# A change to a kernel

A Trainium2 kernel in raw Bass. Each change is traced through the code before it is run; then its result is given, and at the end why.

## The inputs

From the reference program:

~~~python
D_MODEL = 1024
BATCH = 1
SEQ = 512
DEPTH = 2
CTX_LEN = 256
GRID_W = 64
D_MIX = D_MODEL
W_ATTN = D_MIX // 4
W_FOURIER = D_MIX // 4
W_CONV = D_MIX // 4
W_POOL = D_MIX // 4
HEAD_DIM = 64
N_Q_HEADS = W_ATTN // HEAD_DIM
N_KV_HEADS = 2
Q_PER_KV = N_Q_HEADS // N_KV_HEADS
N_FOURIER_HEADS = 4
FOURIER_HEAD_DIM = W_FOURIER // N_FOURIER_HEADS
CONV_WIDTH = 31
POOL_WINDOWS = (2, 4, 8, 16)
POOL_GROUP = W_POOL // len(POOL_WINDOWS)
D_FF = -(-(8 * D_MODEL) // (3 * 256)) * 256
ROPE_THETA = 10000.0
Q_BLOCK = 128
EPS = 1e-6
ATTN_SCALE = HEAD_DIM ** -0.5
OFF_Q = 0
OFF_K = OFF_Q + N_Q_HEADS * HEAD_DIM
OFF_V = OFF_K + N_KV_HEADS * HEAD_DIM
OFF_F = OFF_V + N_KV_HEADS * HEAD_DIM
OFF_C = OFF_F + W_FOURIER
OFF_P = OFF_C + 2 * W_CONV
D_IN = OFF_P + W_POOL
RET_HEADS = 8
RET_DK = 64
RET_DV = 128
RET_CHUNK = 128
CONV_W = 1024
CONV_K = 3
MLA_HEADS = 8
MLA_NOPE = 128
MLA_ROPE = 64
MLA_DV = 128
Q_LORA = 384
KV_LORA = 256
ATTN_BLOCK = 128
ROPE_BASE = 10000.0
def setup_inputs(seed=0):
    out = dict(first_inputs(seed))
    for name, value in second_inputs(seed + 1).items():
        if name != "x":
            out[name + "_2"] = value
    return out
def setup_inputs(seed=0):
    import zlib
    import numpy as np
    out = dict(_drawn_inputs(seed))
    spreads = {}
    factors = {'g_norm1': 3.294,
     'q_norm_g': 8.0,
     'k_norm_g': 8.0,
     'conv_dw_b': 4.54,
     'conv_ln_g': 6.771,
     'conv_ln_b': 6.039,
     'pool_scale': 5.072,
     'post_norm_2': 3.716,
     'even_conv_b_2': 30.727,
     'ret_gn_2': 6.412,
     'q_a_norm_2': 8.0,
     'kv_a_norm_2': 4.925}
    for name, (base, spread) in spreads.items():
        noise = np.random.default_rng([zlib.crc32(name.encode()), seed]).standard_normal(out[name].shape)
        drawn = base * np.exp(spread * noise) if base else spread * noise
        out[name] = __import__('jax').numpy.asarray(drawn.astype(out[name].dtype))
    for name, factor in factors.items():
        out[name] = (out[name] * factor).astype(out[name].dtype)
    return out
~~~

## The kernel

This version passes the check below. Parts that the changes do not touch are left out, as marked.

~~~python
from contextlib import ExitStack
import numpy as np
import concourse.bass as bass
from concourse import mybir
F32 = mybir.dt.float32
F32R = mybir.dt.float32r
BF16 = mybir.dt.bfloat16
I32 = mybir.dt.int32
ALU = mybir.AluOpType
ACT = mybir.ActivationFunctionType
AX = mybir.AxisListType
P = 128
NX, NC = 512, 256
NT = NX + NC
DC = 8
QUARTER = (6, 5, 6, 5)
HID = max(QUARTER)
HN = 384
# ... lines 19 to 33 left out
        self.name, self.kc, self.n, self.j0, self.at = name, kc, n, j0, at
# ... lines 35 to 49 left out
GEMM = {g.name: g for g in GEMMS}
# ... lines 51 to 61 left out
    at = [0, 4, 9, 15, 20]
# ... lines 63 to 100 left out
    at = []
# ... lines 102 to 117 left out
        before = mod_before(k)
# ... lines 119 to 128 left out
        at = max([at, *out])
# ... lines 130 to 153 left out
    at = 0
# ... lines 155 to 169 left out
    at = 0
# ... lines 171 to 176 left out
def wait(eng, sem, value):
    if value > 0:
        eng.wait_ge(sem, value)
# ... lines 180 to 236 left out
def build_program(nc, d):
    stack = ExitStack()
    with stack:
# ... lines 240 to 243 left out
        def sb(name, width, dt=F32):
# ... lines 245 to 247 left out
        X = sb("resid", DC * NT)[:, :].rearrange("p (c t) -> p c t", c=DC)
        scratch_hi = top[0]
        XH = sb("operand_hi", DC * NT, F32R)[:, :].rearrange("p (c t) -> p c t", c=DC)
        scratch_lo = top[0]
        XL = sb("operand_lo", DC * NT, F32R)[:, :].rearrange("p (c t) -> p c t", c=DC)
# ... lines 253 to 260 left out
        stat = sb("stat", 32)
        rootT = sb("rootT", 24)
# ... lines 263 to 266 left out
        def pa(name):
            a, w = PAR[name]
            return par[:, a:a + w]
# ... lines 270 to 272 left out
        ident, ones = co("ident"), co("ones")
# ... lines 274 to 292 left out
        W = [sb(f"work{s}", NT) for s in range(8)]
# ... lines 294 to 333 left out
        Y = at("layer_y", 8 * NX, F32, region + 16 * NX * 4)[:, :].rearrange("p (c t) -> p c t", c=8)
# ... lines 335 to 337 left out
        ce_c, ce_u, ce_y, ce_s, ce_z = (at(n, NX + 2, F32, zone + i * 2112)
# ... lines 339 to 384 left out
        F, S = ps("prod0", 1024), ps("prod1", 2048)
        G = [F, S[:, 0:1024]]
        M0, M1, MM = S[:, 1024:2048], ps("misc1", 512), ps("misc2", 512)
        UB4 = M0[:, 0:HN], M0[:, 512:512 + HN], M1[:, 0:HN], MM[:, 0:HN]
        def sem(name):
            return stack.enter_context(nc.semaphore(name))
        ring_landed = [sem(f"ring_landed{s}") for s in range(RING)]
        panel_done = sem("panel_done")
        bank_free = [sem("bank_free0"), sem("bank_free1")]
# ... lines 394 to 408 left out
        sq_ready, sq_used, sd_ready, rs_ready = sem("sq_ready"), sem("sq_used"), sem("sd_ready"), sem("rs_ready")
        square_ready, square_added = sem("square_ready"), sem("square_added")
        t_ready, operand, operand_lo, odd_lo = sem("t_ready"), sem("operand"), sem("operand_lo"), sem("odd_lo")
        resid_ready = sem("resid_ready")
# ... lines 413 to 417 left out
        conv_tick, dve_step, act_step = sem("conv_tick"), sem("dve_step"), sem("act_step")
# ... lines 419 to 422 left out
            sem("pair_weighed"))
        mp_ready, rb_ready, turned, turn_copied = sem("mp_ready"), sem("rb_ready"), sem("turned"), sem("turn_copied")
        qk_normed, rope_done = sem("qk_normed"), sem("rope_done")
        swapped = [sem(f"swapped{s}") for s in range(2)]
        scores_ready, negmax_ready, exp_done = sem("scores_ready"), sem("negmax_ready"), sem("exp_done")
        probs_ready, probsT_ready, probsT_copied, pv_done = (
            sem("probs_ready"), sem("probsT_ready"), sem("probsT_copied"), sem("pv_done"))
        ln_sum, ln_centered, ln_scaled, ln_act, pool_ready = (
            sem("ln_sum"), sem("ln_centered"), sem("ln_scaled"), sem("ln_act"), sem("pool_ready"))
        decay_landed, ret_scores, ret_masked, ret_pv, ret_copied, ret_normed = (
            [sem(f"decay_landed{s}") for s in range(4)], sem("ret_scores"), sem("ret_masked"), sem("ret_pv"), sem("ret_copied"), sem("ret_normed"))
# ... lines 434 to 439 stand in the diff
            r = PLACE[what]
            eng.wait_ge(ring_landed[r % RING], 16 * (r // RING + 1))
        def freed(eng, j):
            eng.wait_ge(bank_free[BANK[j]], RANK[j])
        def last(name):
            return GEMM[name].j0 + GEMM[name].n - 1
        def win_width(l, p):
            return NT if l == 0 or p in (6, 7, 8) else NX
        def swap_tile(k):
            if k >= 16:
                return dprobs[2 + k % 2]
            if k >= 8:
                return X[:, 2 * (k % 2):2 * (k % 2) + 2, NX:NT]
# ... lines 453 to 465 left out
        def factor(name, c, s=0):
            if name == "eqk":
                return pa("pre")[:, c:c + 1]
            a = 16 * (name == "fin10") + 8 * s + c
            return afac[:, a:a + 1]
        def shift(name, c, s=0):
            m = 2 * ((24 if name == "fin10" else 0) + c) + s
            return pa("mod1")[:, m:m + 1]
        def shift_columns(name):
            m = 48 if name == "fin10" else 0
            return pa("mod1")[:, m:m + 2 * DC].rearrange("p (c s) -> p c s", s=2)
        def passed(eng, name, c):
            if c < DC - 1:
                eng.wait_ge(chunk_passed, (DC - 1) * AHEAD.index(name) + c + 1)
            else:
                eng.wait_ge(panel_done, NTH[GEMM[name].j0 + 1])
        def unit_bank(i, a):
            return G[i % 2][:, NX * a:NX * a + NX]
        def ret_bank(step, a):
# ... lines 485 to 490 stand in the diff
        @block.sync
        def _(sp):
            sp.dma_start(par[:, :], d["par"]).then_inc(par_landed, 16)
            for s in range(4):
                sp.dma_start(X[:, 2 * s:2 * s + 2, :], d["xt"][:, 2 * s:2 * s + 2, :]).then_inc(x_landed[s], 16)
            def slot(r):
                if r < RING:
                    return
                kind, i = ORDER[r - RING]
                if kind == "panel" and i in HALVED:
                    q = next(q for q in range(4) if i < GEMM[f"fout0{q}"].j0)
# ... lines 502 to 517 left out
            def load_own_mod(k):
                own = (k - MOD_RING) % 4 if k < MOD_WOUT else MOD_AT[k - MOD_WOUT][1]
                if k > MOD_WOUT:
# ... lines 521 to 529 left out
                    elif k == MOD_NEXT + 1:
                        sp.wait_ge(rope_done, 8)
                elif k == MOD_WOUT:
                    sp.wait_ge(rope_done, 4)
# ... lines 534 to 540 left out
            def swap(k, chunk, tile):
                wait(sp, rope_done, k - 1)
# ... lines 543 to 570 left out
            for kind, j in ORDER[2:]:
# ... lines 572 to 579 left out
                for l in range(2):
                    if j == GEMM[f"wout{l}"].j0 + 1:
                        sp.wait_ge(panel_done, NTH[last(f"win{l}")])
                        for tb in range(6 - 2 * l):
                            sp.dma_start(dft[tb][:, :], d["dftx"][tb] if tb < 4 else d["dftc"][tb - 4]).then_inc(dft_landed[tb], 16)
                if j == GEMM["wout0"].j0 + 3:
                    sp.wait_ge(operand_lo, OPS["mix0"] + mix_order(0)["pool", 1, 0] + 1)
# ... lines 587 to 600 left out
        def _(pool):
# ... lines 602 to 611 left out
            def block_lows(q, j):
                first = units_of(q)[0]
# ... lines 614 to 636 left out
        def _(pe):
            n = dict(sq=0, inst=0, rope=0, turn=0, added=0, direct=0, spread=0, fy=0)
            def panel(name, p, high, low, width, first, stop, order=range(DC), ready=None, signal=None):
# ... lines 640 to 642 left out
                if first == 0:
                    pe.wait_ge(lo_ready, NTH[j])
                    wait(pe, bank_free[b], RANK[j] - 1)
# ... lines 646 to 659 left out
            def big(name, high, low, width, ready=0, after=None, hidden=None, begin=0, panels=None):
                g = GEMM[name]
                def first_ready(k):
# ... lines 663 to 666 left out
                    else:
                        wait(pe, operand_lo, ready + k + 1)
# ... lines 669 to 684 left out
            def halves(q):
                a, b, c, d = UB4
                first, second = slice(0, HN), slice(HN, NT)
# ... lines 688 to 690 left out
                for u in units_of(q):
                    i0 = 7 * (u - units_of(q)[0])
                    for idx, (bank, (high, low)) in enumerate(steps):
# ... lines 694 to 699 left out
                        if idx == 0:
                            wait(pe, unit_copied, 3 * u)
                        elif idx == 1:
                            wait(pe, unit_sum, 4 * u)
# ... lines 704 to 710 left out
                        for k in range(4):
                            for t, (w, x) in enumerate(((wh, high), (wh, low), (wl, high))):
                                mm = pe.matmul(bank, w[:, k * P:(k + 1) * P], x[:, k, :], start=(idx in (0, 1, 3, 5) and k == 0 and t == 0),
                                               stop=(k == 3 and t == 2), skip_group_check=True)
                        mm.then_inc(unit_done, 1)
            def sum_squares(nchunks, width, sq_tiles, by_head=False, total=None, out=None, gap=0):
                out = MM if out is None else out
                h, nb = (2, width // P) if by_head else (1, width // P)
                sel = co("half") if by_head else ones[:, 0:1]
                wait(pe, sd_ready, n["inst"])
                if total is not None:
                    n["added"] += DC - 1
                    pe.wait_ge(square_added, n["added"])
                for c in range(nchunks):
                    if total is None:
                        n["direct"] += 1
                        pe.wait_ge(sq_ready, n["direct"])
                    square = sq_tiles[n["sq"] % 2] if total is None else total
                    for tb in range(nb):
                        t = tb * P + (gap if tb > 3 else 0)
                        mm = pe.matmul(out[:, h * tb:h * tb + h], square[:, t:t + P], sel,
                                       start=(c == 0 and tb == 0), stop=(c == nchunks - 1 and tb == nb - 1),
                                       skip_group_check=True)
                    mm.then_inc(sq_used, 1)
                    n["sq"] += 1
                n["inst"] += 1
# ... lines 737 to 749 stand in the diff
                wait(pe, rope_done, n["rope"])
                wait(pe, ret_copied, 8 if n["rope"] > 8 else 0)
                keep_busy(4 if total is not None else 0)
                sum_squares(nchunks, width, sq_tiles, by_head, total)
                keep_busy(3)
                spread_roots(width, sq_tiles, free)
                keep_busy(5 if width == NX else 8)
            def walk(name, width, total, sums_at, spread_at):
                wait(pe, rope_done, n["rope"])
                parts = ((0, 0, NX),) if name == "eqk" else ((0, 0, NX // 2), (NX, NX // 2, NX // 2 + 2))
                for i in range(DC + 1):
                    for p in range(2):
# ... lines 762 to 765 left out
                        if k == 0:
                            pe.wait_ge(lo_ready, NTH[j])
                            wait(pe, bank_free[b], RANK[j] - 1)
                        if p == 0:
                            pe.wait_ge(plain_low, DC * AHEAD.index(name) + k + 1)
                        for q, w, x in ((0, whi_of(j), XH), (1, whi_of(j), XL), (2, wlo_of(j), XH)):
# ... lines 772 to 778 left out
                    if i == sums_at:
                        sum_squares(1, width, W, total=total)
                    elif i == spread_at:
                        spread_roots(width, W)
# ... lines 783 to 790 left out
            def attention():
                def scores(i):
                    hp, qb = units2[i]
                    nk = P * (qb + 1)
                    wait(pe, exp_done, 2 * (i - 1))
# ... lines 796 to 803 left out
                def turn_probs(i):
                    for a in range(2):
                        pe.wait_ge(probs_ready, 2 * i + a + 1)
                        wait(pe, probsT_copied, 2 * (i - 1) + a + 1)
# ... lines 808 to 811 left out
                def weigh(hp):
                    for a in range(2):
                        pe.wait_ge(probsT_copied, 2 * (4 * hp + 3) + a + 1)
                        wait(pe, gated, 2 * (hp - 1) + a + 1 if hp else 0)
# ... lines 816 to 819 left out
                def oout(q, blocks):
                    h, j = q // 4, GEMM["oout"].j0 + q
                    pe.wait_ge(lo_ready, NTH[j])
                    for b in blocks:
                        for i in range(2):
                            k = 2 * (q % 4) + i
                            pe.wait_ge(operand_lo, OPS["attn"] + k + 1)
# ... lines 827 to 854 left out
            def mixers(l):
# ... lines 856 to 872 left out
                def between(i, c):
                    for step in BETWEEN[l].get((i, c), []):
                        kind = step[0]
                        if kind == "panel":
                            _, p, first, stop = step
                            panel(f"win{l}", p, xh, xl, win_width(l, p), first, stop)
                        elif kind == "ft":
                            tb = step[1]
# ... lines 881 to 890 left out
                        elif kind == "dft":
                            _, s, a, tb = step
# ... lines 893 to 896 left out
                            pe.wait_ge(dft_landed[tb], 16 * (l + 1))
# ... lines 898 to 954 left out
                def turn_probs(i, c):
                    at = chunk_base(l, i) + c
                    qb, first = pieces(pairs[i])[c]
# ... lines 958 to 964 left out
                def weigh(i, c):
                    h, q0, nq, k0, nk = pairs[i]
                    at = chunk_base(l, i) + c
                    qb, first = pieces(pairs[i])[c]
# ... lines 969 to 978 left out
                def wout(p, first, stop):
                    def ready(k):
                        if k in (0, 1):
                            pe.wait_ge(operand_lo, ops + mix_ops(l) - (0 if k else 2 - l))
# ... lines 983 to 986 left out
                pe.wait_ge(rope_done, n["rope"])
# ... lines 988 to 1005 left out
            def modulate(c):
                bank = (M1, MM)[c % 2]
                wait(pe, mod_read, c - 1)
# ... lines 1009 to 1021 left out
            def first_panels(p, k):
                panel("win0", p, xh, xl, NT, k, k + 1, ready=lambda k: pe.wait_ge(operand_lo, k + 1))
# ... lines 1024 to 1056 left out
            for l in range(2):
# ... lines 1058 to 1060 left out
                def qk_norm(p, l=l):
                    if 2 <= p - 3 <= 5:
                        sum_squares(1, win_width(l, p - 1), W, True)
                    if 2 <= p - 4 <= 5:
                        spread_roots(win_width(l, p - 2), W, lambda: wait(pe, qk_normed, 4 * l + p - 6))
# ... lines 1066 to 1087 left out
            def turn_value(name, j, half=None):
                freed(pe, j)
                turn((vfD if name == "ov" else vfE)[j % 2], NX // P, lambda: wait(pe, turn_copied, n["turn"] - (half is None)), half)
            def ret_scores_step(pair, step):
                if step == 0:
                    pe.wait_ge(rope_done, 8 + 2 * pair + 2)
                wait(pe, ret_masked, 3 * pair - (1 if step == 1 else 0) if step < 2 else 3 * pair + 1)
                if step == 1 and pair == 0:
                    pe.wait_ge(sd_ready, n["inst"])
# ... lines 1097 to 1103 left out
            def ret_weigh(h):
                pe.wait_ge(ret_masked, 3 * (h // 2) + 3)
                pe.wait_ge(turn_copied, 2 + h + 1)
                wait(pe, ret_copied, h)
                if h == 0:
                    pe.wait_ge(rope_done, 16)
                steps = [s for step in RET_STEPS for s in step]
                for q, (jb, c0, cn) in enumerate(steps):
                    mm = pe.matmul(M1[:, jb * P:NX], VE[:, jb, h * P:(h + 1) * P], scT[h % 2][:, c0:c0 + cn],
                                   start=(q == 0), stop=(q == 3))
                mm.then_inc(ret_pv, 1)
            def ev_after(p):
# ... lines 1116 to 1126 left out
                if p == 7:
                    pe.wait_ge(ret_masked, 11)
                    sum_squares(1, NX, W)
            def eg_after(p):
                if p == 0:
                    turn_value("ev", last("ev"), 0)
                if p < 2:
                    ret_weigh(6 + p)
                spread_roots(NX, W, lambda: pe.wait_ge(*((ret_normed, p) if p else (turn_copied, 10))))
                if p < 7:
                    sum_squares(1, NX, W)
            big("eqk", xh, xl, NX, ready=OPS["eqk"], begin=2)
            n["rope"] += 8
            big("ev", xh, xl, NX, after=ev_after)
            big("eg", xh, xl, NX, after=eg_after)
# ... lines 1142 to 1149 stand in the diff
                    sum_squares(3 - p // 2, NX, WL)
                elif p == 1:
                    spread_roots(NX, WL)
                elif p == 3:
                    spread_roots(NX, WL, lambda: pe.wait_ge(t_ready, 4 * DC + 8 + 8 + 3))
            big("ogate", xh, xl, NX, after=latent_norm)
            def turn_resid(p):
                if p not in (1, 5):
                    return
                h = p // 4
                if h == 0:
                    pe.wait_ge(operand_lo, OPS["latent"] + 5)
                    pe.wait_ge(rope_done, n["rope"])
                    pe.wait_ge(sd_ready, n["inst"])
                else:
                    pe.wait_ge(resid_copied, 4)
                for b in range(4):
                    for i in range(4):
                        mm = pe.transpose(token_bank(1, b)[:, P * i:P * i + P], X[:, 4 * h + i, P * b:P * b + P], ident)
# ... lines 1169 to 1171 left out
            n["rope"] += 5
# ... lines 1173 to 1175 left out
            turn_value("ov", last("ov"))
            pe.wait_ge(rope_done, n["rope"])
            attention()
        @block.scalar
        def _(act):
            n = dict(sq=0, added=0, inst=0, mp=0, t=0, turn=0, fy=0)
            eps = co("eps")
# ... lines 1183 to 1187 left out
            def stage(name, evac=None, after=None, norm_follows=False, panels=None):
                g = GEMM[name]
                for p in panels or range(g.n):
                    j, b = g.j0 + p, BANK[g.j0 + p]
                    act.wait_ge(panel_done, NTH[j])
                    if evac is not None:
                        evac(p, G[b], bank_free[b])
                    if name in AHEAD and p < 2:
                        if after is not None:
                            after(p)
                    elif name in BEFORE_AHEAD and p >= g.n - 3:
                        if p == g.n - 3:
                            for k in (2, 3, 4):
                                high(j + k)
                        after(p)
                        if p == g.n - 2:
                            high(j + 4)
                        if name == "wout1" and p == g.n - 2:
                            shift_parts("fin10")
                            for c in range(DC - 1):
                                act.wait_ge(wout_passed, c + 1)
                                plain_part("fin10", c)
                    elif norm_follows and p >= g.n - 2:
                        after(p)
                        if p == g.n - 2:
                            high(j + 2)
                    else:
                        if j + 2 not in THIRD:
                            high(j + 2)
                        if after is not None:
                            after(p)
            def shift_parts(name):
                act.wait_ge(factor_ready, AHEAD.index(name) + 1)
                nc.scalar.activation(XH[:, :, NX:NX + 2], shift_columns(name), ACT.Copy).then_inc(shift_high, 1)
            def plain_part(name, c):
                nc.scalar.activation(XH[:, c, 0:NX], X[:, c, 0:NX], ACT.Copy, scale=factor(name, c)).then_inc(plain_high, 1)
            def norm_behind(name, width):
# ... lines 1225 to 1228 left out
                act.wait_ge(rb_ready, n["inst"])
                nc.scalar.activation(root_copy[:, :], M0[:, 0:NX], ACT.Copy).then_inc(root_copied, 1)
                for c in range(DC):
                    u = unsplit(name, c)[:, 0:NX]
                    act.wait_ge(t_ready, n["t"] + 1)
# ... lines 1234 to 1241 left out
            def ctx_parts():
                for c in range(DC):
# ... lines 1244 to 1246 left out
                    nc.scalar.activation(u, u, ACT.Identity, bias=shift("win1", c, 1)).then_inc(ctx_high, 1)
            def operand_sum(dst, src):
                nc.scalar.activation(dst, src, ACT.Copy).then_inc(t_hi, 1)
            def half_weights(q, i):
                first = units_of(q)[0]
                u, idx = first + i // 7, i % 7
                j = unit_panel(q, u)
                if i >= 4:
                    act.wait_ge(unit_done, 7 * first + i - 3)
# ... lines 1256 to 1266 left out
            def halves(q):
                a, b, c, d = UB4
                first, count = units_of(q)[0], 7 * len(units_of(q))
                fout = GEMM[f"fout0{q}"].j0
                free = max(i for i in range(count) if (i + (q > 0)) % 4 < 2)
# ... lines 1272 to 1275 left out
                for u in units_of(q):
                    i0 = 7 * (u - first)
                    for idx in range(7):
                        act.wait_ge(unit_done, 7 * u + idx + 1)
                        if idx == 0:
                            if u == first and q:
                                act.wait_ge(mod_step, mods_done(max(MOD_WOUT + m for m, (j, own) in enumerate(MOD_AT) if own == 6 and j < fout)))
                            wait(act, half_ready, 2 * u - 2)
                            nc.scalar.activation(P1t[u % 2][:, :], a, ACT.Copy).then_inc(unit_copied, 1)
                        elif idx == 2:
                            wait(act, h_lo, CHUNKS[0, q] + unit_chunk(q, u))
# ... lines 1287 to 1310 left out
            def rms(sources, width, Wt, ready):
                for c, src in enumerate(sources):
                    ready(c)
                    wait(act, sq_used, n["sq"] - 1)
                    nc.scalar.activation(Wt[n["sq"] % 2][:, 0:width], src, ACT.Square).then_inc(sq_ready, 1)
                    n["sq"] += 1
            def square(c, src, width, tile, total, ready):
                ready(c)
                if c > 1:
                    act.wait_ge(square_added, n["added"])
                nc.scalar.activation((total if c == 0 else tile)[:, 0:width], src, ACT.Square).then_inc(square_ready, 1)
                n["added"] += c > 0
                n["sq"] += c == DC - 1
            def root(width, dim, heads=1, source=None, load=False):
                source = MM if source is None else source
                if load:
                    nc.scalar.activation(scrap[:, 0:1], eps, ACT.Sqrt)
                act.wait_ge(sq_used, n["sq"])
                wait(act, rs_ready, n["inst"] - 1)
                k, a = heads * width // P, 12 * (n["inst"] % 2)
                nc.scalar.activation(rootT[:, a:a + k], source[:, 0:k], ACT.Sqrt, bias=eps,
                                     scale=1.0 / dim).then_inc(sd_ready, 1)
                n["inst"] += 1
# ... lines 1334 to 1337 left out
            def norm_mod(l, which, width):
# ... lines 1339 to 1342 left out
                for c in range(DC):
                    act.wait_ge(t_ready, n["t"] + 1)
                    n["t"] += 1
                    for dst in (XH[:, c, :], unsplit(name, c))[:1 + c % 2]:
                        for s, (t0, tn) in enumerate([s for s in SEGS if s[0] < width]):
                            m = 2 * ((24 if which else 0) + c) + s
                            ins = nc.scalar.activation(dst[:, t0:t0 + tn], unsplit(name, c)[:, t0:t0 + tn], ACT.Identity,
                                                       bias=pa(f"mod{l}")[:, m:m + 1])
# ... lines 1351 to 1357 left out
            def first_norm():
                def norm_high(c):
                    act.wait_ge(t_ready, c + 1)
                    for s, (t0, tn) in enumerate(SEGS):
                        ins = nc.scalar.activation(XH[:, c, t0:t0 + tn], W[4 + c % 4][:, t0:t0 + tn], ACT.Identity,
                                                   bias=pa("mod0")[:, 2 * c + s:2 * c + s + 1])
# ... lines 1364 to 1390 left out
            def attention():
                def exps(i):
                    nk = P * (units2[i][1] + 1)
                    act.wait_ge(negmax_ready, i + 1)
                    for a in range(2):
                        wait(act, probsT_ready, 2 * (i - 2) + a + 1 if i > 1 else 0)
                        s = 2 * (i % 4) + a
                        nc.scalar.activation(dprobs[2 * (i % 2) + a][:, 0:nk], unit_bank(i, a)[:, 0:nk], ACT.Exp,
                                             bias=stat[:, 8 + s:9 + s], scale=192.0 ** -0.5,
# ... lines 1400 to 1433 left out
            def mixers(l, win_out):
# ... lines 1435 to 1437 left out
                def between(i, c):
                    for step in BETWEEN[l].get((i, c), []):
# ... lines 1440 to 1442 left out
                        elif kind == "ft":
                            tb = step[1]
# ... lines 1445 to 1458 left out
                        elif kind == "silu":
                            act.wait_ge(ln_scaled, l + 1)
                            for a in range(2):
                                nc.scalar.activation(acc[:, a, 0:wide], acc[:, a, 0:wide], ACT.Silu, scale=pa(f"lng{l}")[:, a:a + 1],
                                                     bias=pa(f"lnb{l}")[:, a:a + 1]).then_inc(ln_act, 1)
# ... lines 1464 to 1468 left out
                def exps(i):
# ... lines 1470 to 1472 left out
                    for a in range(2):
                        act.wait_ge(pair_negmax, 2 * (before + i) + a + 1)
                        for qb in range(nq):
                            u, t = 4 * (i % 2) + nq * a + qb, nk * qb
                            ins = nc.scalar.activation(W[2 * (i % 2) + a][:, t:t + nk], S[:, 1024 * a + t:1024 * a + t + nk], ACT.Exp,
                                                       bias=stat[:, 8 + u:9 + u], scale=0.125, accum_out=stat[:, 16 + u:17 + u])
# ... lines 1479 to 1509 left out
            for l in range(2):
# ... lines 1511 to 1518 left out
                def win_out(p, src, free, l=l, segs=segs):
                    tw = win_width(l, p)
                    if l and p == 0:
                        freed(act, GEMM["win1"].j0)
                        nc.scalar.activation(acc[:, 0, 0:tw], acc[:, 0, 0:tw], ACT.Sigmoid, bias=stat[:, 0:1]).then_inc(gate_done, 1)
# ... lines 1524 to 1535 left out
                    ins.then_inc(free, 1)
                def qk_norm(p, l=l):
# ... lines 1538 to 1545 left out
                    if p == 10:
                        n["turn"] += 1
                        act.wait_ge(turned, n["turn"])
                        nc.scalar.activation(vtok[:, 0:NT], M0[:, 0:NT], ACT.Copy).then_inc(turn_copied, 1)
# ... lines 1550 to 1566 left out
                if l == 1:
                    act.wait_ge(rope_done, 8)
                    act.wait_ge(mod_step, mods_done(MOD_LATE - 1))
                    act.dma_start(sinT[:, :].bitcast(I32), d["pos"]).then_inc(rope_landed, 16)
                for q in range(4):
                    g = GEMM[f"fin{l}{q}"]
                    def silu(p, src, free, g=g):
# ... lines 1574 to 1577 left out
                        if g.name == "fin10" and p == 0:
                            freed(act, g.j0)
                            nc.scalar.activation(fsilu[:, 0:NX], fsilu[:, 0:NX], ACT.Silu, bias=stat[:, 0:1]).then_inc(gate_done, 1)
                        elif p % 2 == 0:
# ... lines 1582 to 1584 left out
                            nc.scalar.activation(fsilu[:, 0:width], src[:, 0:width], ACT.Silu).then_inc(free, 1)
# ... lines 1586 to 1632 left out
            def value_out(name, tiles):
                return lambda p, src, free: nc.scalar.activation(tiles[(GEMM[name].j0 + p) % 2][:, 0:NX], src[:, 0:NX],
                                                                 ACT.Copy).then_inc(free, 1)
            def head_copy(h):
# ... lines 1637 to 1639 left out
                nc.scalar.activation(RT[:, h, :], M1[:, 0:NX], ACT.Copy).then_inc(ret_copied, 1)
            def head_square(h):
                rms([RT[:, h, :]], NX, W, lambda _: act.wait_ge(ret_copied, h + 1))
# ... lines 1643 to 1655 left out
            def qk_out(p, src, free):
                if p > 1:
                    nc.scalar.activation(QK[:, QK_ORDER[p], :], src[:, 0:NX], ACT.Copy).then_inc(free, 1)
            stage("eqk", qk_out, lambda p: load_decay(p - 2) if p in (2, 3) else None)
            stage("ev", value_out("ev", vfE), ev_after)
            def eg_out(p, src, free):
                if p > 1:
                    act.wait_ge(t_ready, n["t"] - 1)
                nc.scalar.activation(W[4 + p % 2][:, 0:NX], src[:, 0:NX], ACT.Silu).then_inc(free, 1)
            def eg_norm(p):
# ... lines 1666 to 1669 left out
                if p + 1 < 8:
                    root(NX, 128)
                if p + 2 < 8:
                    head_square(p + 2)
                act.wait_ge(t_ready, n["t"] + 1)
                n["t"] += 1
                nc.scalar.activation(MH[:, p, :], W[6 + p % 2][:, 0:NX], ACT.Copy).then_inc(operand, 1)
            stage("eg", eg_out, eg_norm)
            stage("eout0")
            t0 = n["t"]
            def ce_out(p, src, free):
                if p % 4 == 3:
                    act.wait_ge(t_ready, t0 + p // 4)
                    nc.scalar.activation(ce_s[:, 0:NX], src[:, 0:NX], ACT.Silu).then_inc(free, 1)
            def ce_high(p):
                if p % 4 == 3:
                    act.wait_ge(t_ready, t0 + p // 4 + 1)
# ... lines 1687 to 1698 stand in the diff
            stage("oin", oin_out)
            rms([LAT[:, c, :] for c in range(3)], NX, WL, lambda c: freed(act, GEMM["oin"].j0 + c))
            def latent_norm(p):
                if p == 0:
                    root(NX, 384)
                    rms([LAT[:, c, :] for c in range(3, 5)], NX, WL, lambda c: freed(act, GEMM["oin"].j0 + 3 + c))
                elif p == 2:
                    root(NX, 256)
                    normed_high(LQH, 3, WL)
                elif p == 4:
                    normed_high(LKH, 2, WL)
            stage("ogate", lambda p, src, free: nc.scalar.activation(SG[:, p, :], src[:, 0:NX], ACT.Silu).then_inc(free, 1),
                  latent_norm)
            def oq_out(p, src, free):
                if p < 8:
                    nc.scalar.activation(QN[:, p, :], src[:, 0:NX], ACT.Copy).then_inc(free, 1)
                else:
                    nc.scalar.activation(QR[:, 2 * (p - 8):2 * (p - 8) + 2, :],
                                         src[:, 0:NX].rearrange("p (a t) -> p a t", a=2), ACT.Copy).then_inc(free, 1)
            act.wait_ge(operand_lo, OPS["latent"] + 5)
# ... lines 1719 to 1723 left out
            stage("oq", oq_out, copy_resid)
            stage("ok", lambda p, src, free: nc.scalar.activation(KN[:, p, :], src[:, 0:NX], ACT.Copy).then_inc(free, 1))
            stage("ov", value_out("ov", vfD), lambda p: by_token(VO, p - 1) if p else None)
            by_token(VO, 7)
            act.wait_ge(rope_done, 21)
            act.dma_start(gain[:, :], d["gain"]).then_inc(gain_landed, 16)
            attention()
            def token_squares(h, b):
                nc.scalar.activation(WL[4 * h + b][:, :], token_bank(h, b)[:, 0:NX], ACT.Square,
                                     accum_out=stat[:, 4 * h + b:4 * h + b + 1]).then_inc(token_square, 1)
# ... lines 1734 to 1740 left out
            for b in range(4):
# ... lines 1742 to 1744 left out
                nc.scalar.activation(stat[:, 12 + b:13 + b], stat[:, 4 + b:5 + b], ACT.Sqrt, bias=stat[:, 8 + b:9 + b],
                                     scale=1.0 / 1024).then_inc(token_root, 1)
        @block.vector
        def _(dve):
            n = dict(inst=0, step=0, rope=0, squared=0, added=0, spread=0, op=0, conv=0, tap=0)
            def link(ins):
                n["step"] += 1
                ins.then_inc(dve_step, 1)
                dve.wait_ge(dve_step, n["step"])
            def add_square(c, width, tile, total):
                n["squared"] += 1
                if c:
                    dve.wait_ge(square_ready, n["squared"])
                    wait(dve, square_added, n["added"])
                    nc.vector.tensor_tensor(total[:, 0:width], total[:, 0:width], tile[:, 0:width], ALU.add).then_inc(square_added, 1)
                    n["added"] += 1
            def invert_roots(width, Wt, heads=1, via=None):
                dve.wait_ge(sd_ready, n["inst"] + 1)
                k, a = heads * width // P, 12 * (n["inst"] % 2)
                sd = rootT[:, a:a + k]
                r = sd if via is None else via[:, 0:k]
                wait(dve, rb_ready, n["inst"] - 1)
                link(nc.vector.reciprocal(r, sd))
                nc.vector.tensor_copy(Wt[2 + n["inst"] % 2][:, 0:width].rearrange("p (k f) -> p k f", k=k),
                                      r.unsqueeze(2).broadcast_to([P, k, P // heads])).then_inc(rs_ready, 1)
                n["inst"] += 1
            def inverted(width):
                n["spread"] += 1
                dve.wait_ge(rb_ready, n["spread"])
                return M0[:, 0:width]
# ... lines 1775 to 1783 left out
            def low_operand(dst, src, hi, scale=None):
                dve.wait_ge(operand, n["op"] + 1)
                if scale is None:
                    ins = nc.vector.tensor_tensor(dst, src, hi.bitcast(F32), ALU.subtract)
                else:
                    ins = nc.vector.scalar_tensor_tensor(dst, src, scale, hi.bitcast(F32), ALU.mult, ALU.subtract)
                ins.then_inc(operand_lo, 1)
                n["op"] += 1
# ... lines 1792 to 1798 left out
            def first_norm():
                def low(c):
# ... lines 1801 to 1805 left out
                    ins.then_inc(operand_lo, 1)
                invert_roots(NT, W)
                for c in range(DC):
# ... lines 1809 to 1811 left out
                    if c >= 4:
                        dve.wait_ge(operand_lo, c - 3)
# ... lines 1814 to 1816 left out
                    ins.then_inc(t_ready, 1)
# ... lines 1818 to 1823 left out
            def norm_mod(l, which, width):
# ... lines 1825 to 1828 left out
                def low(c):
# ... lines 1830 to 1835 left out
                    ins.then_inc(operand_lo, 2)
                for c in range(DC):
                    if c >= 4 and c % 2:
                        dve.wait_ge(odd_lo, odds + (c - 4) // 2 + 1)
                    elif c >= 4:
                        dve.wait_ge(operand_lo, ops + c - 2)
# ... lines 1842 to 1845 left out
                    ins.then_inc(t_ready, 1)
# ... lines 1847 to 1892 left out
            def norm_plain(sources, gain, Wt, high, low):
                r = invert(NX, Wt)
                for c in range(len(sources) + 1):
                    if c < len(sources):
                        if c >= 2:
                            dve.wait_ge(operand_lo, n["op"])
                        nc.vector.scalar_tensor_tensor(Wt[6 + c % 2][:, 0:NX], sources[c], gain[:, c:c + 1], r,
                                                       ALU.mult, ALU.mult).then_inc(t_ready, 1)
                    if c:
                        low_operand(low[:, c - 1, 0:NX], Wt[6 + (c - 1) % 2][:, 0:NX], high[:, c - 1, 0:NX])
            def norm_post(Yt, gain, Wt):
                r = invert(NX, Wt)
                for c in range(DC):
                    t = Wt[4 + c % 2][:, 0:NX]
                    link(nc.vector.scalar_tensor_tensor(t, Yt[:, c, :], gain[:, c:c + 1], r, ALU.mult, ALU.mult))
                    nc.vector.tensor_tensor(X[:, c, 0:NX], X[:, c, 0:NX], t, ALU.add).then_inc(resid_ready, 1)
            def rope(chunk, three=False):
                k, tmp = n["rope"], swap_tile(n["rope"])
# ... lines 1911 to 2187 left out
            for l in range(2):
# ... lines 2189 to 2343 left out
                for q in range(4):
# ... lines 2345 to 2347 left out
                    for p in range(g.n if l else PLAIN_FIRST if q == 0 else 0):
# ... lines 2349 to 2351 left out
                        if p % 2:
# ... lines 2353 to 2361 left out
                            else:
                                wait(dve, h_lo, e)
# ... lines 2364 to 2397 left out
            for pair in range(4):
                for step in range(3):
                    dve.wait_ge(ret_scores, 3 * pair + step + 1)
                    for a in range(2):
                        if step == 0:
                            dve.wait_ge(decay_landed[2 * (pair % 2) + a], 16 * (pair // 2 + 1))
                            wait(dve, ret_pv, 2 * pair - 1 + a)
# ... lines 2405 to 2415 left out
            for p in range(8):
# ... lines 2417 to 2421 left out
                if p > 1:
                    dve.wait_ge(operand_lo, n["op"] - 1)
                elif p == 0:
                    dve.wait_ge(turn_copied, 10)
                nc.vector.tensor_tensor(W[6 + p % 2][:, 0:NX], W[4 + p % 2][:, 0:NX], RT[:, p, :], ALU.mult).then_inc(t_ready, 1)
                low_operand(ML[:, p, :], W[6 + p % 2][:, 0:NX], MH[:, p, :])
            g = GEMM["eout0"]
            for p in range(8):
                j, b = g.j0 + p, BANK[g.j0 + p]
                dve.wait_ge(panel_done, NTH[j])
                nc.vector.tensor_copy(Y[:, p, :], G[b][:, 0:NX]).then_inc(bank_free[b], 1)
# ... lines 2433 to 2435 left out
            for p in range(g.n):
# ... lines 2437 to 2440 left out
                if u == 0:
                    dve.wait_ge(operand_lo, ops + i)
                    nc.vector.tensor_copy(ce_c[:, 0:NX], G[b][:, 0:NX]).then_inc(bank_free[b], 1)
                elif u == 1:
                    freed(dve, j - 1)
                    nc.vector.tensor_tensor(ce_u[:, 2:NX + 2], G[b][:, 0:NX], ce_c[:, 0:NX], ALU.mult).then_inc(bank_free[b], 1)
                    freed(dve, j)
                    w = [par[:, 3 * i + cwa + t:3 * i + cwa + t + 1] for t in range(3)]
                    nc.vector.tensor_scalar(ce_y[:, 0:NX], ce_u[:, 0:NX], w[0], par[:, i + cba:i + cba + 1], ALU.mult,
                                            ALU.add).then_inc(ce_tick, 1)
                    for t in (1, 2):
                        dve.wait_ge(ce_tick, 3 * i + t)
                        nc.vector.scalar_tensor_tensor(ce_y[:, 0:NX], ce_u[:, t:NX + t], w[t], ce_y[:, 0:NX], ALU.mult,
                                                       ALU.add).then_inc(ce_tick, 1)
                elif u == 2:
                    dve.wait_ge(ce_tick, 3 * i + 3)
                    nc.vector.tensor_tensor(ce_c[:, 0:NX], G[b][:, 0:NX], ce_y[:, 0:NX], ALU.mult).then_inc(bank_free[b], 1)
                else:
                    freed(dve, j - 1)
                    freed(dve, j)
                    nc.vector.tensor_tensor(ce_z[:, 0:NX], ce_c[:, 0:NX], ce_s[:, 0:NX], ALU.mult).then_inc(t_ready, 1)
                    low_operand(ML[:, i, :], ce_z[:, 0:NX], MH[:, i, :])
            g = GEMM["eout1"]
            freed(dve, last("eout0"))
            freed(dve, last("eout0") - 1)
            for p in range(8):
                j, b = g.j0 + p, BANK[g.j0 + p]
# ... lines 2468 to 2478 stand in the diff
            for c in range(4):
                freed(dve, GEMM["oq"].j0 + 8 + c)
                rope(QR[:, 2 * c:2 * c + 2, :], True)
            attention()
            def token_gain(h, b):
                dve.wait_ge(token_square, 4 * h + b + 1)
                return nc.vector.tensor_tensor(WY[4 * h + b][:, :], token_bank(h, b)[:, 0:NX], gain[:, NX * h:NX * h + NX], ALU.mult)
            dve.wait_ge(gain_landed, 16)
            for b in range(4):
                token_gain(0, b)
            nc.vector.tensor_scalar(stat[:, 8:12], stat[:, 0:4], 1.0 / 1024, EPS, ALU.mult, ALU.add).then_inc(token_bias, 1)
            for b in range(4):
                link(token_gain(1, b))
                dve.wait_ge(token_root, b + 1)
                link(nc.vector.reciprocal(stat[:, 12 + b:13 + b], stat[:, 12 + b:13 + b]))
                for h in range(2):
                    nc.vector.scalar_tensor_tensor(token_resid(h, b), WY[4 * h + b][:, :], stat[:, 12 + b:13 + b],
# ... lines 2496 to 2645 left out
~~~

## The check

Each version is built for the chip and then run in the instruction-level simulator with its race detector on. The run must end, and the outputs must be finite and agree with the reference within bounds. A version can fail by a data race, a semaphore race, a deadlock, NaN or inf, wrong values, a read of memory that it has not written, or a refusal by the build. The simulator fills memory that was never written with NaN and refuses most reads of bytes that still belong to an earlier tile.

## Change 1, to the kernel above

~~~diff
--- before.py
+++ after.py
@@ -434,6 +434,8 @@
         ce_tick, trig = sem("ce_tick"), sem("trig")
         resid_turned, resid_copied, gain_landed, token_done = (
             sem("resid_turned"), sem("resid_copied"), sem("gain_landed"), sem("token_done"))
+        x_square, x_added, gained_square, gained_added = sem("x_square"), sem("x_added"), sem("gained_square"), sem("gained_added")
+        totals_ready, pair_sums, pair_total = sem("totals_ready"), sem("pair_sums"), sem("pair_total")
         token_square, token_bias, token_root, token_out = (
             sem("token_square"), sem("token_bias"), sem("token_root"), sem("token_out"))
         def landed(eng, what):
@@ -485,6 +487,7 @@
             return (M0[:, 512:1024], MM[:, 0:512])[a] if step == 1 else (F[:, 512:1024], S[:, 512:1024])[a]
         def token_bank(h, b):
             return ((F[:, 0:512], F[:, 512:1024], S[:, 0:512], S[:, 512:1024]), (M0[:, 0:512], M0[:, 512:1024], M1[:, 0:512], MM[:, 0:512]))[h][b]
+        PAIR_TOTALS = W[4], W[6], W[7]
         def token_resid(h, b):
             return X[:, 4 * h + b, 0:NX]
         block = stack.enter_context(nc.Block())
@@ -737,13 +740,13 @@
             def keep_busy(count, out=M1):
                 for _ in range(count):
                     pe.matmul(out[:, 0:256], ones, con[:, 0:256], start=True, stop=True)
-            def spread_roots(width, sq_tiles, free=None):
+            def spread_roots(width, sq_tiles, free=None, at=0):
                 pe.wait_ge(rs_ready, n["spread"] + 1)
                 if free is not None:
                     free()
                 r = sq_tiles[2 + n["spread"] % 2]
                 for tb in range(width // P):
-                    mm = pe.transpose(M0[:, tb * P:(tb + 1) * P], r[:, tb * P:(tb + 1) * P], ident)
+                    mm = pe.transpose(M0[:, at + tb * P:at + (tb + 1) * P], r[:, tb * P:(tb + 1) * P], ident)
                 mm.then_inc(rb_ready, 1)
                 n["spread"] += 1
             def rms(nchunks, width, sq_tiles, by_head=False, free=None, total=None):
@@ -1142,8 +1145,21 @@
             big("eout0", lambda k: MH[:, k, :], lambda k: ML[:, k, :], NX, ready=OPS["eg"])
             big("econv", xh, xl, NX)
             big("eout1", lambda k: MH[:, k, :], lambda k: ML[:, k, :], NX, ready=OPS["econv"])
-            rms(1, NX, W, total=W[1])
-            rms(DC, NX, W, free=lambda: pe.wait_ge(resid_ready, DC))
+            wait(pe, rope_done, n["rope"])
+            wait(pe, ret_copied, 8)
+            keep_busy(4)
+            sum_squares(1, NX, W, total=W[1])
+            pe.wait_ge(totals_ready, 1)
+            for s, tile in enumerate(PAIR_TOTALS):
+                for tb in range(NX // P):
+                    mm = pe.matmul(M1[:, 4 * s + tb:4 * s + tb + 1], tile[:, tb * P:(tb + 1) * P], ones[:, 0:1],
+                                   start=(s == 0 and tb == 0), stop=(s == 2 and tb == NX // P - 1), skip_group_check=True)
+            mm.then_inc(pair_sums, 1)
+            n["inst"] += 1
+            spread_roots(NX, W)
+            keep_busy(6, S[:, NX:2 * NX])
+            spread_roots(NX, W, at=NX)
+            keep_busy(4, S[:, NX:2 * NX])
             big("oin", xh, xl, NX, ready=OPS["oin"])
             def latent_norm(p):
                 if p in (0, 2):
@@ -1687,12 +1703,25 @@
                     nc.scalar.activation(MH[:, p // 4, :], ce_z[:, 0:NX], ACT.Copy).then_inc(operand, 1)
             stage("econv", ce_out, ce_high)
             n["t"] += 8
-            stage("eout1", None, lambda p: square(p, Y[:, p, :], NX, W[0], W[1], lambda c: freed(act, GEMM["eout1"].j0 + c)), True)
+            def residual_square(c):
+                wait(act, x_added, c - 1)
+                nc.scalar.activation(W[4 if c == 0 else 5][:, 0:NX], X[:, c, 0:NX], ACT.Square).then_inc(x_square, 1)
+            def eout_squares(p):
+                square(p, Y[:, p, :], NX, W[0], W[1], lambda c: freed(act, GEMM["eout1"].j0 + c))
+                wait(act, gained_added, p - 1)
+                nc.scalar.activation(W[7 if p == 0 else 3][:, 0:NX], Y[:, p, :], ACT.Square,
+                                     scale=pa("post")[:, p:p + 1]).then_inc(gained_square, 1)
+                for c in ((0, 1), (2,), (3,), (4,), (5,), (6,), (7,), ())[p]:
+                    residual_square(c)
+            stage("eout1", None, eout_squares, True)
             root(NX, 1024, load=True)
             high(GEMM["oin"].j0 + 1)
-            rms([X[:, c, 0:NX] for c in range(DC)], NX, W, lambda c: act.wait_ge(resid_ready, c + 1))
-            root(NX, 1024)
             high(GEMM["oin"].j0 + 2)
+            act.wait_ge(pair_total, 1)
+            wait(act, rs_ready, n["inst"] - 1)
+            a = 12 * (n["inst"] % 2)
+            nc.scalar.activation(rootT[:, a:a + 4], stat[:, 28:32], ACT.Sqrt, bias=eps, scale=1.0 / 1024).then_inc(sd_ready, 1)
+            n["inst"] += 1
             normed_high(XH, DC, W)
             def oin_out(p, src, free):
                 nc.scalar.activation(LAT[:, p, :] if p < 5 else kr[:, 0:NX], src[:, 0:NX], ACT.Copy).then_inc(free, 1)
@@ -2468,11 +2497,49 @@
                 dve.wait_ge(panel_done, NTH[j])
                 nc.vector.tensor_tensor(Y[:, p, :], G[b][:, 0:NX], Y[:, p, :], ALU.add).then_inc(bank_free[b], 1)
                 add_square(p, NX, W[0], W[1])
-            freed(dve, last("eout1"))
-            freed(dve, last("eout1") - 1)
-            norm_post(Y, pa("post")[:, 0:8], W)
-            dve.wait_ge(resid_ready, 8)
-            norm_plain([X[:, c, 0:NX] for c in range(DC)], pa("pre")[:, 8:16], W, XH, XL)
+                freed(dve, j)
+                cross = nc.vector.scalar_tensor_tensor(W[6 if p == 0 else 2][:, 0:NX], Y[:, p, :], pa("post")[:, p:p + 1], X[:, p, 0:NX],
+                                                       ALU.mult, ALU.mult)
+                link(cross)
+                if p:
+                    link(nc.vector.tensor_tensor(W[6][:, 0:NX], W[6][:, 0:NX], W[2][:, 0:NX], ALU.add))
+                    dve.wait_ge(x_square, p + 1)
+                    wait(dve, x_added, p - 1)
+                    nc.vector.tensor_tensor(W[4][:, 0:NX], W[4][:, 0:NX], W[5][:, 0:NX], ALU.add).then_inc(x_added, 1)
+                    dve.wait_ge(gained_square, p + 1)
+                    wait(dve, gained_added, p - 1)
+                    ins = nc.vector.tensor_tensor(W[7][:, 0:NX], W[7][:, 0:NX], W[3][:, 0:NX], ALU.add)
+                    ins.then_inc(gained_added if p < 7 else totals_ready, 1)
+            post_norm, pre_norm = pa("post")[:, 0:8], pa("pre")[:, 8:16]
+            first = rootT[:, 12 * (n["inst"] % 2):12 * (n["inst"] % 2) + 4]
+            total = stat[:, 28:32]
+            invert_roots(NX, W)
+            dve.wait_ge(pair_sums, 1)
+            link(nc.vector.tensor_tensor(total, M1[:, 8:12], first, ALU.mult))
+            link(nc.vector.scalar_tensor_tensor(total, M1[:, 4:8], 2.0, total, ALU.mult, ALU.add))
+            link(nc.vector.tensor_tensor(total, total, first, ALU.mult))
+            link(nc.vector.tensor_tensor(total, M1[:, 0:4], total, ALU.add))
+            nc.vector.tensor_scalar(total, total, 0.0, None, ALU.max).then_inc(pair_total, 1)
+            first = inverted(NX)
+            def residual(c):
+                t = W[4 + c % 2][:, 0:NX]
+                link(nc.vector.scalar_tensor_tensor(t, Y[:, c, :], post_norm[:, c:c + 1], first, ALU.mult, ALU.mult))
+                nc.vector.tensor_tensor(X[:, c, 0:NX], X[:, c, 0:NX], t, ALU.add).then_inc(resid_ready, 1)
+            residual(0)
+            invert_roots(NX, W)
+            residual(1)
+            inverted(NX)
+            for c in range(DC + 1):
+                if c < DC:
+                    if c >= 2:
+                        dve.wait_ge(operand_lo, n["op"])
+                    dve.wait_ge(resid_ready, c + 1)
+                    nc.vector.scalar_tensor_tensor(W[6 + c % 2][:, 0:NX], X[:, c, 0:NX], pre_norm[:, c:c + 1], M0[:, NX:2 * NX],
+                                                   ALU.mult, ALU.mult).then_inc(t_ready, 1)
+                if c + 2 < DC:
+                    residual(c + 2)
+                if c:
+                    low_operand(XL[:, c - 1, 0:NX], W[6 + (c - 1) % 2][:, 0:NX], XH[:, c - 1, 0:NX])
             norm_plain([LAT[:, c, :] for c in range(3)], pa("qa"), WL, LQH, LQL)
             norm_plain([LAT[:, c, :] for c in range(3, 5)], pa("kva"), WL, LKH, LKL)
             rope(kr[:, 0:NX])
~~~

### Trace

1. Inventory, in the diff's order.
 - Seven semaphores are added: `x_square`, `x_added`, `gained_square`, `gained_added`, `totals_ready`, `pair_sums`, `pair_total`.
 - `PAIR_TOTALS = W[4], W[6], W[7]` is added.
 - `spread_roots` gains `at`, a column offset in M0.
 - PE: the second `rms(DC, ...)` becomes 12 one-column matmuls into M1[:, 0:12]. A second spread goes to M0[:, 512:1024], and `keep_busy` targets S[:, 512:768].
 - ACT: `eout_squares` writes W[3], W[4], W[5] and W[7]. `high(oin+2)` moves earlier. The second root reads stat[:, 28:32].
 - DVE: the cross product goes to W[6]/W[2] and the sums to W[4]/W[7]. The second norm's total is computed algebraically, and residual and norm are interleaved.

2. Does the eout1 handshake deadlock?
 - ACT p=0: `square` writes W[1], gained writes W[7], and residual_square(0) and (1) write W[4] and W[5] (waits -1 and 0 are skipped). x_square=2, gained_square=1.
 - DVE p=0 computes only the cross into W[6].
 - DVE p=1 waits for x_square 2, adds W[5], x_added=1; it then waits for gained_square 2.
 - ACT p=1: gained into W[3] (wait 0), then residual_square(2) waits for x_added 1. DVE gives that before it needs anything further from ACT.
 - p=4: ACT gained waits for gained_added 3 (DVE step 3), and residual_square(5) waits for x_added 4. DVE's x add at step 4 needs x_square 5, issued at ACT step 3.
 - p=7: ACT waits for gained_added 6 and has no residual square. DVE waits for x_square 8, gained_square 8 and own counts of 6. Steps 1 to 6 supply gained_added 6; step 7 raises `totals_ready`. No cycle.

3. Are the temporaries overwritten too soon? W[5] is rewritten for c only after x_added reaches c-1, and W[3] for p only after gained_added reaches p-1. W[2] is read by a linked add before the next cross. W[6] is accumulated under `link`. W[4] and W[7] wait for their previous add. Each read-after-write on DVE therefore has a semaphore, as the Trainium skill's VectorE page requires.

4. Who used W[2..7] before? The eg stage did. Its readers on DVE and PE finish before DVE frees eout1's panels (`inverted` waits for rb_ready, `low_operand` for operand). ACT enters `eout_squares` after `freed(act, eout1.j0 + c)`. The ce tiles have their own `zone`; its address against W is left out.

5. Does `totals_ready` cover W[4]'s last add, which raised only x_added? The increment is on a later DVE instruction. The skill pages describe the VectorE queue as strict FIFO, with a next op held until the pipe drains. The kernel also depends on later-instruction completion elsewhere: `token_gain(0, b)` has no increment, and its tile is read after later links. W[6] is linked and W[7] carries the increment itself.

6. PE sums.
 - `keep_busy(4)` writes M1 after `wait(pe, ret_copied, 8)`.
 - The first pair matmul has start and clears the bank's bits; the other 11 columns then overwrite. s=0 gives columns 0:4 (x squared), s=1 gives 4:8 (cross), s=2 gives 8:12 (gained).
 - DVE reads after `pair_sums`. Later keep_busy calls move to S[:, 512:768], so nothing collides with M1.
 - Is that half of G[1] free? Panels here are NX wide and use S[:, 0:512]. The last other user was ret_bank step 2, and ret_weigh(6) waited for ret_masked 12. Free.

7. Counters, with k the first instance.
 - PE inst: +1 in sum_squares, +1 by hand; ACT does two roots, DVE two inverts, PE two spreads. All advance by 2.
 - Dropped together: 8 sq_ready with 8 `direct`, and 8 sq_used with ACT's 8 n["sq"]. Parity of sq is kept.
 - The second sqrt writes the other rootT half after rs_ready k, whose reader was k-1. `first` keeps half k%2, untouched until latent.

8. Algebra: total = gained·r, then 2·cross + that, then ·r, then + x squared. This is sum((x + r·g·y)²). `first` is the in-place reciprocal, linked. ACT's Square with scale g gives (g·y)². `eps` and 1/1024 are applied in the second Sqrt. Only one operand per DVE op is in PSUM. The final max by 0.0 guards rounding. stat is 32 wide, so 28:32 fits, and DVE writes it before ACT's read behind `pair_total`.

9. Chain over the engines: PE sum, sq_used; ACT root, sd_ready; DVE invert, rs_ready. PE pair matmuls need only totals_ready, and come before the spread. DVE then waits for pair_sums and raises pair_total; PE spread raises rb_ready for `inverted`. DVE does residual(0) and waits for the second sd_ready, which ACT gives after pair_total. PE's second spread follows. No loop.

10. `high(oin+2)` now precedes the second root. Could it hang or overwrite? It formerly also ran before any oin panel, so it needs no oin panel done. The body of `high`, THIRD and that buffer's address are left out; nothing printed shows a conflict.

11. Residual loop.
 - residual(0) writes W[4] and the c=0 norm writes W[6], both after PE's reads, by `pair_sums`.
 - residual(c+2) rewrites W[4+c%2] after the add of c, with a linked instruction in between (for c=0: residual(1)'s link).
 - X is overwritten after x_square 8 was waited for, so ACT's reads are done. Each norm waits for `resid_ready, c + 1`: c=0 needs 1, c=5 needs 6, c=7 needs 8, supplied at iteration 5.
 - W[6+c%2] at c>=2 waits for operand_lo of c-2; `low_operand` had waited for ACT's copy. At c=8 only the low of 7 runs, so 8 operands match OPS.

12. M0: DVE reads `first` in 0:512 while PE writes 512:1024, a different 2 KiB bank. The second half is read only after the second `inverted`. Latent's spread rewrites 0:512 after an rs_ready that DVE raises behind all residuals.

13. Operands: the pointer scale on ACT and the [P,1] scalar on DVE are legal forms. Seven more semaphores count against the 256 on the core, of which some are reserved; the existing total cannot be formed from the printed lines.

14. Weighing: no printed line yields a fault. The riskiest new access is PE's read of W[4], closed by `ins.then_inc(... totals_ready, 1)` with in-order DVE completion. What remains is the unseen `high` buffer and aliases of W during eout1. The forecast is that the version should pass.

Verdict before the run: it passes the check (chance of passing: 82 in 100).

### Result

The version passed the check. It also gave the right result on a Trainium2 chip.

## Why change 1 passed

A near version failed with a data race:

~~~text
RaceCondition: Single-core race (core 0)
WRITE(work1_76) without proper synchronization with prior op WRITE(ce_u_145) which is DVE instruction #1654, but this WRITE is only synchronized with DVE instructions through #1653.
[cut]
~~~

From that version to this one (the hunks that bear on the fault; one other is left out):

~~~diff
--- before.py
+++ after.py
@@ -488,5 +488,5 @@
         def token_bank(h, b):
             return ((F[:, 0:512], F[:, 512:1024], S[:, 0:512], S[:, 512:1024]), (M0[:, 0:512], M0[:, 512:1024], M1[:, 0:512], MM[:, 0:512]))[h][b]
-        PAIR_TOTALS = ce_c, ce_u, W[4]
+        PAIR_TOTALS = W[4], W[6], W[7]
         def token_resid(h, b):
             return X[:, 4 * h + b, 0:NX]
@@ -2499,15 +2499,15 @@
                 add_square(p, NX, W[0], W[1])
                 freed(dve, j)
-                cross = nc.vector.scalar_tensor_tensor((ce_u if p == 0 else ce_y)[:, 0:NX], Y[:, p, :], pa("post")[:, p:p + 1], X[:, p, 0:NX],
+                cross = nc.vector.scalar_tensor_tensor(W[6 if p == 0 else 2][:, 0:NX], Y[:, p, :], pa("post")[:, p:p + 1], X[:, p, 0:NX],
                                                        ALU.mult, ALU.mult)
                 link(cross)
                 if p:
-                    link(nc.vector.tensor_tensor(ce_u[:, 0:NX], ce_u[:, 0:NX], ce_y[:, 0:NX], ALU.add))
+                    link(nc.vector.tensor_tensor(W[6][:, 0:NX], W[6][:, 0:NX], W[2][:, 0:NX], ALU.add))
                     dve.wait_ge(x_square, p + 1)
                     wait(dve, x_added, p - 1)
-                    nc.vector.tensor_tensor(ce_c[:, 0:NX], ce_c[:, 0:NX], ce_s[:, 0:NX], ALU.add).then_inc(x_added, 1)
+                    nc.vector.tensor_tensor(W[4][:, 0:NX], W[4][:, 0:NX], W[5][:, 0:NX], ALU.add).then_inc(x_added, 1)
                     dve.wait_ge(gained_square, p + 1)
                     wait(dve, gained_added, p - 1)
-                    ins = nc.vector.tensor_tensor(W[4][:, 0:NX], W[4][:, 0:NX], W[5][:, 0:NX], ALU.add)
+                    ins = nc.vector.tensor_tensor(W[7][:, 0:NX], W[7][:, 0:NX], W[3][:, 0:NX], ALU.add)
                     ins.then_inc(gained_added if p < 7 else totals_ready, 1)
             post_norm, pre_norm = pa("post")[:, 0:8], pa("pre")[:, 8:16]
~~~

The easiest place to break was where the cross total lives. `cross` is issued on VectorE right after the panel's `Y` add. ScalarE is released by that same add (`freed(act, GEMM["eout1"].j0 + c)`), then writes `W[1]` in `square`. Nothing orders `cross` against that write, so the two must not share bytes.

The near version put the cross total in `ce_u`. Its message says that the write of `work1_76` was synchronized with VectorE only through #1653, while the write of `ce_u_145` was #1654. Likely #1653 is the `Y` add of panel 0, #1654 is `cross` at p=0, and the late write is ScalarE's first square into `W[1]`. The message therefore shows that `ce_u` overlaps `W[1]`; the `zone` address is left out.

An order alone would not have helped: `W[1]` and `ce_u` both have to hold running totals until TensorE reads them.

The line that keeps it right is `W[6 if p == 0 else 2]`, with `PAIR_TOTALS = W[4], W[6], W[7]`. The list `W = [sb(f"work{s}", NT) for s in range(8)]` makes these separate buffers. `link`, `x_square`, `x_added`, `gained_square`, `gained_added`, `totals_ready` and `pair_sums` then order the totals' writers and readers. The rule about unordered writes to shared bytes comes from the message.

The trace in hindsight. The outcome was reached without closing the main risk, the sharing of bytes between the ce tiles and `W`. Step 4 is false in "The ce tiles have their own `zone`": the near message shows `ce_u_145` sharing bytes with `work1_76`. It also names only the eg stage as the earlier user of that space, though econv's ce tiles lie at least partly in it. Steps 2, 3, 5 to 9 and 11 carry the pass; their counts hold on recount (x_square 8, gained_added 6, 12 matmuls, 8 operands). Steps 4 and 10 rested on left-out lines, the `zone` address and the body of `high`. The simulator pass settles both doubts for this version there, and the chip run gave the right result. The semaphore total in step 13 was accepted by the build.

To carry over. When a change keeps new running totals in scratch tiles placed by address, check which live tiles share those bytes, and whether the signal that frees the other engine comes before the new write.
